# A change to a kernel

A Trainium2 kernel in raw Bass. Each change is traced through the code before it is run; then its result is given, and at the end why.

## The inputs

From the reference program:

~~~python
D_MODEL = 2048
BATCH = 1
SEQ = 256
DEPTH = 2
HEAD_DIM = 128
ROT_DIM = HEAD_DIM // 4
ROPE_THETA = 500000.0
NORM_EPS = 1e-6
DIL_GROUPS = ((128, 1), (512, 4), (2048, 16))
A_SLOTS = D_MODEL // 512
A_HEADS = A_SLOTS * len(DIL_GROUPS)
A_WIDTH = A_SLOTS * HEAD_DIM
B_Q_HEADS = D_MODEL // 256
B_KV_HEADS = B_Q_HEADS // 4
B_HALF_WINDOW = 128
B_WIDTH = B_Q_HEADS * HEAD_DIM
C_HEADS = D_MODEL // 256
C_DK = 128
C_DV = 128
C_WIDTH = C_HEADS * C_DV
C_CHUNK = 64
N_BRANCHES = 3
SPLIT_SIZES = (
    3 * A_HEADS * HEAD_DIM,
    A_WIDTH,
    B_Q_HEADS * HEAD_DIM,
    B_KV_HEADS * HEAD_DIM,
    B_KV_HEADS * HEAD_DIM,
    B_WIDTH,
    C_HEADS * C_DK,
    C_HEADS * C_DK,
    C_HEADS * C_DK,
    C_HEADS * C_DV,
    C_WIDTH,
    N_BRANCHES * D_MODEL,
)
IN_COLS = sum(SPLIT_SIZES)
kernel_name = "hybrid_dilated_window_hgrn2_encoder"
_drawn_inputs = setup_inputs
def setup_inputs(seed: int = 0) -> dict:
    key = jax.random.key(seed)
    ks = jax.random.split(key, 12)
    f32 = jnp.float32
    def dense(k, shape, fan_in):
        return jax.random.normal(k, shape, f32) * (fan_in ** -0.5)
    return {
        "x": jax.random.normal(ks[0], (BATCH, SEQ, D_MODEL), f32),
        "pre_norm": 1.0 + 0.05 * jax.random.normal(ks[1], (DEPTH, D_MODEL), f32),
        "post_norm": 1.0 + 0.05 * jax.random.normal(ks[2], (DEPTH, D_MODEL), f32),
        "w_in": dense(ks[3], (DEPTH, D_MODEL, IN_COLS), D_MODEL),
        "sink_logits": 0.5 * jax.random.normal(ks[4], (DEPTH, B_Q_HEADS), f32),
        "hgrn_lower_bounds": 0.5 * jax.random.normal(ks[5], (DEPTH, C_HEADS * C_DK), f32),
        "hgrn_norm": 1.0 + 0.05 * jax.random.normal(ks[6], (DEPTH, C_WIDTH), f32),
        "w_branch_a": dense(ks[7], (DEPTH, A_WIDTH, D_MODEL), A_WIDTH),
        "w_branch_b": dense(ks[8], (DEPTH, B_WIDTH, D_MODEL), B_WIDTH),
        "w_branch_c": dense(ks[9], (DEPTH, C_WIDTH, D_MODEL), C_WIDTH),
        "w_out": dense(ks[10], (DEPTH, D_MODEL, D_MODEL), D_MODEL),
    }
def setup_inputs(seed=0):
    import zlib
    import numpy as np
    out = dict(_drawn_inputs(seed))
    spreads = {}
    factors = {'sink_logits': 8.0}
    for name, (base, spread) in spreads.items():
        noise = np.random.default_rng([zlib.crc32(name.encode()), seed]).standard_normal(out[name].shape)
        drawn = base * np.exp(spread * noise) if base else spread * noise
        out[name] = __import__('jax').numpy.asarray(drawn.astype(out[name].dtype))
    for name, factor in factors.items():
        out[name] = (out[name] * factor).astype(out[name].dtype)
    return out
~~~

## The kernel

This version passes the check below. Parts that the changes do not touch are left out, as marked.

~~~python
from collections import namedtuple
from contextlib import ExitStack
import numpy as np
import concourse.bass as bass
from concourse import mybir
ALU = mybir.AluOpType
ACT = mybir.ActivationFunctionType
AX = mybir.AxisListType
F32 = mybir.dt.float32
F32R = mybir.dt.float32r
BF16 = mybir.dt.bfloat16
U8 = mybir.dt.uint8
P = 128
D = 2048
T = 256
MT = T // P
DEPTH = 2
KT = D // P
CW = 512
QK = 4
TILE = QK * CW
EPS = 1e-6
HD = 128
ROT = HD // 4
HALF = ROT // 2
THETA = 500000.0
SCALE = float(HD) ** -0.5
NEG = -1e30
GROUPS = ((128, 1), (512, 4), (2048, 16))
NG = len(GROUPS)
assert GROUPS[0][1] == 1 and all(dil % MT == 0 for _, dil in GROUPS[1:])
A_COLS = T + (NG - 1) * P
MASK_COLS = A_COLS + T
SLOTS = D // 512
BQ = D // 256
BKV = BQ // 4
BWIN = 128
CH = D // 256
LEVELS = 8
TINY = 1e-18
LN_TINY = float(-np.log(TINY))
CHUNKS = [("rope_qa", g, KT) for g in range(NG)] + [("rope_ka", g, KT) for g in range(NG)]
# ... lines 43 to 50 left out
STEP_OF = []
STEPS = []
# ... lines 53 to 55 left out
NSTEPS = len(STEPS)
OUT0 = len(CHUNKS) - 4
STEPS[STEP_OF[OUT0]:STEP_OF[OUT0 + 2]] = [(OUT0 + i, q) for i in range(2) for q in range(3)] + [(OUT0, 3), (OUT0 + 1, 3)]
ENDS = {_s: _c for _s, (_c, _q) in enumerate(STEPS) if _q == CHUNKS[_c][2] // QK - 1}
def end_of(kind, i):
    c = [n for n, x in enumerate(CHUNKS) if x[:2] == (kind, i)][0]
    return STEP_OF[c] + CHUNKS[c][2] // QK - 1
TURNED = [c for c, x in enumerate(CHUNKS) if x[0].startswith("rope") or x[0] in ("c_q", "c_zf", "c_zb")]
ROPED = [c for c in TURNED if CHUNKS[c][0].startswith("rope")]
MERGES = [c for c, x in enumerate(CHUNKS) if x[0].startswith("merge")]
A_UNITS = SLOTS * MT
B_UNITS = BKV * MT
UNITS = [end_of("v_a", NG - 1) + 2 + 2 * u for u in range(A_UNITS)]
UNITS += [end_of("rope_kv", 0) + 5 + 2 * u for u in range(B_UNITS)]
TURN_A = UNITS[A_UNITS - 1] + 9
TURN_B = [UNITS[-1] + 6, UNITS[-1] + 8]
REC = [TURN_B[1] + 2 + 15 * u for u in range(4)]
FIRST_LEVEL = 7
TILE_COLS = 32
BLOCK_AT = {2: (-3, -2, -1, 0), 6: (-3, -2, -1, 0), 7: (0,)}
KEEPS_AHEAD = {4: (1,), 5: (2,)}
KEEPS_BEHIND = {3: (-1, 0), 7: (3, 4), 8: (5, 6)}
Z_A_END = end_of("z_a", 3)
TURN_C = [REC[0] + 20, REC[1] + 19, REC[3] + 5, REC[3] + FIRST_LEVEL + 12]
SPLIT_C = [REC[3] + 1, REC[3] + 3, TURN_C[2] + 2, TURN_C[3] + 2]
assert SPLIT_C[0] > Z_A_END + 1
LANDING = 4
ROUNDED = 3
assert NSTEPS % LANDING == 0
SP_EXTRA = TURN_C[3] + 3 + LANDING
assert TURN_C[3] + 2 < end_of("z_c", 0) and SP_EXTRA + 6 < STEP_OF[CHUNKS.index(("out", 0, KT))]
APART_AT = 6
MASKS_AT = 7
PART_AT = [10, 12, 14, 16]
TOTAL = DEPTH * NSTEPS
assert STEP_OF[1] == LANDING and NSTEPS - STEP_OF[OUT0 + 3] == LANDING
X_TILES = [(0, 0), (1, 0), (0, 1), (1, 1), (2, 0), (2, 1), (3, 0), (3, 1)]
X_LAST = [(p, m) for m in range(MT) for p in range(4)]
WARM = 11
SILUS = [c for c, x in enumerate(CHUNKS) if x[0].startswith("gate") or x[0] == "c_q"]
SPLIT = 1280
PIECE = D // 4
PARAMS = KT + CH + BQ + DEPTH * CH + 1
def build(nc, W, X, X_TURNED, CONST, MASKS, LMASKS, PAR, POST, OUT):
    out_v = OUT.rearrange("b (m p) d -> p (b m) d", p=P)
    x_v = X.rearrange("b (m p) d -> p (b m) d", p=P)
    with ExitStack() as ctx:
        def sb(name, shape, dt=F32):
            return ctx.enter_context(nc.sbuf_tensor(name, shape, dt))
        def sem(name):
            return ctx.enter_context(nc.semaphore(name))
# ... lines 107 to 126 left out
        probsT = wide[:, 1028:2052]
        scores_a = [scores[:, b * A_COLS:(b + 1) * A_COLS] for b in range(2)]
        probsT_a = [probsT[:, b * A_COLS:(b + 1) * A_COLS] for b in range(2)]
        const = sb("const", [P, P + MT * ROT * 2])
        par = sb("par", [P, PARAMS])
        masks = sb("masks", [P, MT, MASK_COLS], BF16)
        lmasks = sb("lmasks", [P, LEVELS - 1, P], U8)
        lbs = sb("lbs", [P, 8, CH])
        small = sb("small", [P, 64])
        small2 = sb("small2", [P, 64])
        half_neg = sb("half_neg", [P, 1])
        warm = sb("warm", [P, P])
        extra = sb("extra", [P, 4, 512])
        def piece(at, shape, dt=F32):
            n = int(np.prod(shape))
            v = arena[:, at * K1 // 4: at * K1 // 4 + n]
            if len(shape) == 2:
                return v.rearrange("p (a b) -> p a b", b=shape[1])
            if len(shape) == 3:
                return v.rearrange("p (a b c) -> p a b c", b=shape[1], c=shape[2])
            return v
# ... lines 148 to 160 left out
        PI = piece(40, [2, 512])
        RX = piece(44, [2, 512])
        EQ = piece(48, [4, 512])
        S_diag = piece(56, [4, P])
# ... lines 165 to 204 left out
        acc = [ctx.enter_context(nc.psum_tensor(f"acc{i}", [P, MT * CW], F32)) for i in range(2)]
        side = [ctx.enter_context(nc.psum_tensor(f"side{i}", [P, MT * CW], F32)) for i in range(2)]
        accv = [a[:, :].rearrange("p (m c) -> p m c", m=MT) for a in acc]
        def acc_of(layer, c):
            return (layer + c) % 2
# ... lines 210 to 219 left out
        masks_landed = sem("masks_landed")
# ... lines 221 to 224 left out
        pe_step = sem("pe_step")
        dve_chain, pool_chain = sem("dve_chain"), sem("pool_chain")
        names = """acc_free0 acc_free1 x_landed
            x_squared x_rstd_ready apart_landed x_turned xT_hi_ready xT_ready
            staged roped turned tanhed scored masked probs probs_turned probs_copied attended
            normed branch_turned branch_hi branch_lo lb_ready rec_prep rec_exp logs_ready mixed grams
            decays scanned kept taken rec_out rec_squared rec_rstd_ready rec_y gated summed out_half out_squared out_summed
            out_rstd x_new parted_hi parted_lo""".split()
        PerLayer = namedtuple("PerLayer", names)
        of_layer = [PerLayer(*[sem(f"{n}_{layer}") for n in names]) for layer in range(DEPTH)]
        flat = lambda v: v.rearrange("p h t -> p (h t)")
        turns = [(TURN_A, gate_a, 4, aT_hi[:, :, :], aT_lo[:, :, :], None, flat(ab_turned))]
        for r in range(2):
# ... lines 238 to 248 left out
        TURN_AT = {t[0]: n for n, t in enumerate(turns)}
        def split_at(s):
            return SPLIT_C.index(s) + 3 if s in SPLIT_C else TURN_AT.get(s - 2) if s - 2 not in TURN_C else None
# ... lines 252 to 264 left out
        def halves(v, level):
            w = v.rearrange("p (n two l) -> p n two l", two=2, l=1 << level)
            return w[:, :, 0, :], w[:, :, 1, :]
        def apart(v):
            return v.rearrange("p (t m) -> p m t", m=MT)
        def unit(u):
            if u < A_UNITS:
                h, m = divmod(u, MT)
                q = [apart(qaT[:, g * SLOTS + h, :])[:, m] for g in range(NG)]
                k = [apart(kaT[:, g * SLOTS + h, :]) for g in range(NG)]
                return q, [k[0]] + [v[:, m] for v in k[1:]], m
            kv, m = divmod(u - A_UNITS, MT)
            q = [qbT[:, 4 * kv + i, m * P:(m + 1) * P] for i in range(4)]
            return q, [kbT[:, kv, :]] * 4, m
        def key_tiles(u):
            if u < A_UNITS:
                return [(t * P, 0, t) for t in range(MT)] + [(T + (g - 1) * P, g, u % MT) for g in range(1, NG)]
            return [(257 * i + t * P, i, t) for i in range(4) for t in range(MT)]
        LAST = len(UNITS) - 1
        def attended_at(u):
            return UNITS[u] + (5 if u < A_UNITS or u == LAST else 3)
        def rec_views(u):
            g, j = u // 2, 2 * (u % 2)
            flat = lambda v: v[:, j:j + 2, :].rearrange("p h t -> p (h t)")
            return flat(cq[g]), cz_both[g][:, :, j * T:(j + 2) * T], cv[g], gate_c[g], 4 * g + j, j
        def grams_at(s):
            last = [(u, s - 1 - REC[u] - FIRST_LEVEL) for u in range(4)]
            return [(u, l + i) for u, l in last if l in BLOCK_AT for i in BLOCK_AT[l]]
        def keys(l):
            return (EQ[:, 1], EQ[:, 2], wide[:, 512:1024], extra[:, 3], extra[:, 0])[(l + 1) % 5]
        def decayed_q(l):
            return (S_off_flat, EQ[:, 3], extra[:, 1], extra[:, 2])[l % 4]
        def gram_bank(l):
            n = (l + 1) % 4
            return side[n // 2][:, n % 2 * 512:n % 2 * 512 + 512]
        def met(l, part):
            of = part * TILE_COLS
            if l == LEVELS - 2:
                return of, (1 - of // 64) * 64, 64
            if l == LEVELS - 3:
                return of, (part ^ 1) * TILE_COLS, TILE_COLS
            return of, of, TILE_COLS
        def crossed(v, first, apart_by, level, step=1):
            w = v.rearrange("p a b -> p (a b)") if len(v.shape) == 3 else v
            n, length = 512 >> (level + 1), 1 << level
            at = w[:, first:first + 1]
            return bass.AP(at.tensor, at.offset, [at.ap[0], [apart_by, 2], [2 * length, n], [step, length]])
        def parted(dst, src, i):
            cols = slice(4 * i, 4 * i + 4)
            return (dst[:, cols, :].rearrange("p k (m t) -> p k m t", m=MT),
                    src[:, cols, :].rearrange("p k (t m) -> p k m t", m=MT).bitcast(F32))
        def tile_of(v, tile):
            p, m = tile
            return v[:, m, p * PIECE:(p + 1) * PIECE]
        def x_bank(n):
            return side[n % 4 // 2][:, n % 2 * 512:n % 2 * 512 + 512]
        def turn_x(pe, S, n):
            p, m = X_TILES[n]
            if n >= 4:
                pe.wait_ge(S.xT_ready, 4 * (n - 3))
            for i in range(4):
                k = 4 * p + i
                ins = pe.transpose(x_bank(n)[:, i * P:(i + 1) * P], x_sb[:, m, k * P:(k + 1) * P], ident)
            ins.then_inc(S.x_turned, 1)
        def split_x_hi(act, S, n):
            p, m = X_TILES[n]
            act.wait_ge(S.x_turned, n + 1)
            for i in range(4):
                k = 4 * p + i
                act.activation(xT_hi[:, k, m * P:(m + 1) * P], x_bank(n)[:, i * P:(i + 1) * P], ACT.Copy,
                               scale=pre_gain[:, k:k + 1]).then_inc(S.xT_hi_ready, 1)
        def split_x_lo(dve, S, n):
            p, m = X_TILES[n]
            cols = slice(m * P, (m + 1) * P)
            dve.wait_ge(S.xT_hi_ready, 4 * n + 4)
            for i in range(4):
                k = 4 * p + i
                dve.scalar_tensor_tensor(out=xT_lo[:, k, cols], in0=x_bank(n)[:, i * P:(i + 1) * P],
                                         scalar=pre_gain[:, k:k + 1], in1=xT_hi[:, k, cols].bitcast(F32),
                                         op0=ALU.mult, op1=ALU.subtract).then_inc(S.xT_ready, 1)
        def half_tile(g, n):
            return W[g][n * P // 2:(n + 1) * P // 2].rearrange("a (b c) -> (a b) c", b=2)
        def first_gain(p, i):
            return x_turned_in[:, p, QK * T + i:QK * T + i + 1]
        def split_first_hi(act, p):
            act.wait_ge(x_turned_landed[p], 16)
            for i in range(QK):
                act.activation(xT_hi[:, QK * p + i, :], x_turned_in[:, p, i * T:(i + 1) * T], ACT.Copy,
                               scale=first_gain(p, i)).then_inc(of_layer[0].xT_hi_ready, 1)
        def split_first_lo(dve, p):
            for i in range(QK):
                k = QK * p + i
                dve.wait_ge(of_layer[0].xT_hi_ready, k + 1)
                dve.scalar_tensor_tensor(out=xT_lo[:, k, :], in0=x_turned_in[:, p, i * T:(i + 1) * T],
                                         scalar=first_gain(p, i), in1=xT_hi[:, k, :].bitcast(F32), op0=ALU.mult,
                                         op1=ALU.subtract).then_inc(of_layer[0].xT_ready, 1)
        def times_landed(g):
            return g // LANDING + (g % LANDING >= 2)
        def w_hi_of(act, g):
            return act.activation(w_hi[:, g % ROUNDED, :], raw[:, g % LANDING, :], ACT.Copy)
        def w_lo_of(eng, g, cols):
            return eng.tensor_tensor(w_lo[:, g % LANDING, cols], raw[:, g % LANDING, cols], w_hi[:, g % ROUNDED, cols].bitcast(F32),
                                     ALU.subtract)
        DVE_COLS, POOL_COLS = slice(0, SPLIT), slice(SPLIT, TILE)
        def evacuated(eng, S, c):
            if c in TURNED:
                eng.wait_ge(S.staged, TURNED.index(c) + 1)
            else:
                eng.wait_ge((S.acc_free0, S.acc_free1)[c % 2], len([x for x in range(c % 2, c + 1, 2) if x not in TURNED]))
        with nc.Block() as block:
            @block.sync
            def _(sp):
                def weights(g):
                    sp.dma_start(raw[:, g % LANDING, :], W[g]).then_inc(w_landed[g % LANDING], 16)
                def x_turned_of(p):
                    sp.dma_start(x_turned_in[:, p, :], X_TURNED[p]).then_inc(x_turned_landed[p], 16)
                def x_of(m):
                    sp.dma_start(x_sb[:, m, :], x_v[:, m, :]).then_inc(x_in[m], 16)
                def store(layer, order, n):
                    sp.wait_ge(of_layer[layer].x_new, n + 1)
                    sp.dma_start(tile_of(out_v, order[n]), tile_of(x_sb, order[n])).then_inc(x_stored, 16)
                x_turned_of(0)
                sp.dma_start(raw[:, 0, 2 * CW:], half_tile(0, 1)).then_inc(w0_landed[1], 16)
                x_turned_of(1)
                for n in range(2):
                    cols = slice(2 * n * CW, 2 * (n + 1) * CW)
                    sp.dma_start(raw[:, 1, cols], half_tile(1, n)).then_inc(w1_landed[n], 16)
                x_turned_of(2)
                weights(2)
                x_turned_of(3)
                sp.dma_start(par[:, :], PAR[0]).then_inc(par_landed, 16)
                sp.dma_start(const[:, :], CONST).then_inc(const_landed, 16)
                weights(3)
                x_of(0)
                for layer in range(DEPTH):
                    S = of_layer[layer]
                    for s in range(NSTEPS):
                        g = layer * NSTEPS + s + LANDING
                        if g < TOTAL:
                            sp.wait_ge(pe_step, g - LANDING + 1)
                            weights(g)
                        if layer == 0 and s == 0:
                            x_of(1)
                        if layer == 0 and s == 1:
                            sp.dma_start(y[:, 0, 0:MT * MASK_COLS], MASKS).then_inc(masks_landed, 16)
                        if layer == 0 and s == 2:
                            sp.dma_start(y[:, 1, 0:(LEVELS - 1) * P], LMASKS).then_inc(masks_landed, 16)
                        if s == APART_AT:
                            sp.wait_ge(S.x_rstd_ready, 1)
                            for i in range(MT):
                                part = slice(i * P // MT, (i + 1) * P // MT)
                                for m in range(MT):
                                    sp.dma_start(apart_pair[part, m], rstd_pair[m:P:MT, i]).then_inc(S.apart_landed, 16)
                        if layer and s == 0:
                            for n in range(6, 8):
                                store(layer - 1, X_TILES, n)
                        p = s + LANDING - SP_EXTRA
                        if 0 <= p < 4:
                            if p == 0:
                                sp.wait_ge(S.branch_lo, 7)
                                if layer:
                                    sp.wait_ge(x_stored, 128 * layer)
                            cols = slice(p * PIECE, (p + 1) * PIECE)
                            sp.dma_start(x_sb[:, :, cols], (out_v if layer else x_v)[:, :, cols]).then_inc(S.x_landed, 16)
                        if p == 4:
                            sp.dma_start(post_gain, POST[layer].partition_broadcast(P)).then_inc(S.x_landed, 16)
                            if layer + 1 < DEPTH:
                                sp.dma_start(par[:, :], PAR[layer + 1]).then_inc(par_landed, 16)
                    if layer + 1 < DEPTH:
                        for n in range(6):
# ... lines 435 to 439 left out
            def _(pool):
                count = [0]
                def link(ins):
                    count[0] += 1
                    ins.then_inc(pool_chain, 1)
                    pool.wait_ge(pool_chain, count[0])
                def lo(g):
                    pool.wait_ge(hi_ready, g)
                    w_lo_of(pool, g, POOL_COLS).then_inc(lo_pool, 1)
                def power(dst, src, mean):
                    n = src.shape[1]
                    link(pool.tensor_scalar(dst, src, mean, EPS, ALU.mult, ALU.add))
                    return pool.tensor_tensor(dst, dst, half_neg[:, :].broadcast_to([P, n]), ALU.pow)
                pool.memset(half_neg[:, :], -0.5)
                pool.memset(out_sq[:, :, 4:5], EPS).then_inc(eps_ready, 1)
                for layer in range(DEPTH):
                    S = of_layer[layer]
# ... lines 457 to 499 left out
            def _(act):
                def hi(g):
                    act.wait_ge(w_landed[g % LANDING], 16 * times_landed(g))
                    if g >= ROUNDED:
                        act.wait_ge(pe_step, g - ROUNDED + 1)
                    w_hi_of(act, g).then_inc(hi_ready, 1)
                def out_square(layer, i, m):
                    c = OUT0 + i
                    of_it = of_layer[layer]
                    act.activation(stage[:, m, :], accv[acc_of(layer, c)][:, m, :], ACT.Square, scale=D ** -0.5,
                                   accum_out=out_sq[:, m, i:i + 1]).then_inc(of_it.out_squared, 1)
                def x_square(S, m):
                    act.activation(wide[:, 0:D], x_sb[:, m, :], ACT.Square,
                                   accum_out=x_sumsq[:, m:m + 1]).then_inc(S.x_squared, 1)
                def scaled(dst, src, func, scale, done=None):
                    for m in range(MT):
                        ins = act.activation(dst[:, m], src[:, m], func, scale=scale[:, m:m + 1])
                    if done is not None:
                        ins.then_inc(done, 1)
# ... lines 519 to 521 left out
                for layer in range(DEPTH):
                    S = of_layer[layer]
# ... lines 524 to 562 left out
                    for s in range(3, NSTEPS):
# ... lines 564 to 661 left out
                        for u in range(4):
                            d = s - REC[u]
                            head = rec_views(u)[4]
                            if d == 1:
# ... lines 666 to 671 left out
                                act.wait_ge(S.rec_exp, 5 * u + 1)
                                act.activation(EQ[:, 0:2], EQ[:, 0:2], ACT.Exp, scale=-1.0).then_inc(S.rec_exp, 1)
                                act.wait_ge(S.rec_exp, 5 * u + 2)
                                act.activation(EQ[:, 2:4], EQ[:, 0:2], ACT.Ln, bias=1.0).then_inc(S.rec_exp, 1)
                            if d == 3:
                                act.wait_ge(S.rec_prep, 2 * u + 1)
                                act.activation(EQ[:, 2:4], PI, ACT.Exp)
                                act.activation(EQ[:, 0:2], RX, ACT.Exp, scale=-1.0).then_inc(S.rec_exp, 1)
                            if d == 5:
                                act.wait_ge(S.rec_prep, 2 * u + 2)
# ... lines 682 to 687 left out
                            if 0 <= l < LEVELS:
                                if l == 0:
                                    act.wait_ge(S.logs_ready, u + 1)
                                else:
                                    if l >= 4:
                                        act.wait_ge(S.grams, (LEVELS + 1) * u + l - 3)
                                    act.wait_ge(S.scanned, (LEVELS - 1) * u + l)
                                n, L = 512 >> (l + 1), 1 << l
                                act.activation(crossed(keys(l), 0, L, l), crossed(RX, 0, 512 + L, l), ACT.Exp, scale=-1.0)
                                act.wait_ge(S.mixed, (LEVELS + 1) * u + l + 1)
                                act.activation(crossed(EQ[:, 0], 0, L, l), crossed(PI, 0, 512 + L, l),
                                               ACT.Exp).then_inc(S.decays, 1)
                            if d == FIRST_LEVEL + 8:
                                act.wait_ge(S.grams, (LEVELS + 1) * (u + 1))
                                act.activation(S_off_flat, gram_bank(LEVELS - 1), ACT.Copy).then_inc(S.taken, 1)
                            if d == FIRST_LEVEL + 10:
                                act.wait_ge(S.rec_out, u + 1)
                                for i in range(4):
                                    ins = act.activation(wide[:, i * P:(i + 1) * P], side[1][:, i * P:(i + 1) * P], ACT.Square,
                                                         scale=0.5, accum_out=rec_sq[:, i:i + 1])
                                ins.then_inc(S.rec_squared, 1)
                    act.wait_ge(S.out_half, 1)
                    act.wait_ge(S.out_squared, 6)
                    out_square(layer, 3, 0)
                    if layer + 1 < DEPTH:
                        hi((layer + 1) * NSTEPS + 1)
                    else:
                        act.wait_ge(pe_step, TOTAL)
                        act.wait_ge(S.out_squared, 7)
                        out_square(layer, 3, 1)
            @block.vector
            def _(dve):
                count = [0]
                def link(ins):
                    count[0] += 1
                    ins.then_inc(dve_chain, 1)
                    dve.wait_ge(dve_chain, count[0])
                def lo(g):
                    dve.wait_ge(hi_ready, g)
                    w_lo_of(dve, g, DVE_COLS).then_inc(lo_dve, 1)
                def out_scaled(layer, i, m):
                    c = OUT0 + i
                    return dve.tensor_tensor(y[:, m, i * CW:(i + 1) * CW], accv[acc_of(layer, c)][:, m],
                                             post_gain[:, i * CW:(i + 1) * CW], ALU.mult)
                def out_chunk(layer, i):
                    S = of_layer[layer]
                    dve.wait_ge(S.branch_turned, 8 + i)
                    for m in range(MT):
                        dve.wait_ge(S.out_squared, 2 * i + m + 1)
                        ins = out_scaled(layer, i, m)
                    ins.then_inc((S.acc_free0, S.acc_free1)[(OUT0 + i) % 2], 1)
                def out_sum(S, m):
                    dve.wait_ge(S.out_squared, 7 + m)
                    dve.tensor_reduce(sumsq[:, m:m + 1], out_sq[:, m, :], AX.X, ALU.add).then_inc(S.out_summed, 1)
                def renew(layer, tile):
                    S, (p, m) = of_layer[layer], tile
                    dve.wait_ge(S.out_rstd, m + 1)
                    if p < 3 or m == 1 or layer + 1 < DEPTH:
                        evacuated(dve, S, OUT0 + p)
                    dve.scalar_tensor_tensor(out=tile_of(x_sb, tile), in0=tile_of(y, tile), scalar=rstd[:, m:m + 1],
                                             in1=tile_of(x_sb, tile), op0=ALU.mult, op1=ALU.add).then_inc(S.x_new, 1)
# ... lines 749 to 762 left out
                def rope(c, n):
                    dve.wait_ge(S.staged, TURNED.index(c) + 1)
                    st = stage[:, :, 0:n * HD].rearrange("p m (h d) -> p m h d", d=HD)
                    ta = ropes[:, 0, 0:MT * n * ROT].rearrange("p (m h r) -> p m h r", m=MT, h=n)
                    tb = ropes[:, 1, 0:MT * n * ROT].rearrange("p (m h r) -> p m h r", m=MT, h=n)
                    wide_ = lambda v, w: v[:, :, None, :].broadcast_to([P, MT, n, w])
                    dve.tensor_tensor(ta, st[:, :, :, 0:ROT], wide_(cosT, ROT), ALU.mult)
                    dve.tensor_tensor(tb[:, :, :, 0:HALF], st[:, :, :, HALF:ROT], wide_(sinT[:, :, 0:HALF], HALF), ALU.mult)
                    link(dve.tensor_tensor(tb[:, :, :, HALF:ROT], st[:, :, :, 0:HALF], wide_(sinT[:, :, HALF:ROT], HALF),
                                           ALU.mult))
                    dve.tensor_tensor(st[:, :, :, 0:ROT], ta, tb, ALU.add).then_inc(S.roped, 1)
                def turn_blocks(dst, src, blocks):
                    for b in blocks:
                        ch, pos = slice(b // 4 * 32, b // 4 * 32 + 32), slice(b % 4 * 32, b % 4 * 32 + 32)
                        ins = dve.transpose(dst[ch].rearrange("p h (m t) -> p m h t", m=MT)[:, :, :, pos],
                                            src[pos].rearrange("p m (h d) -> p m h d", d=HD)[:, :, :, ch])
                    return ins
                def turn_probs(b, blocks):
                    by_tile = lambda v: v.rearrange("p (n k) -> p n k", k=P)
                    for block in blocks:
                        keys_, queries = slice(block // 4 * 32, block // 4 * 32 + 32), slice(block % 4 * 32, block % 4 * 32 + 32)
                        ins = dve.transpose(by_tile(probsT_a[b][keys_])[:, :, queries],
                                            by_tile(scores_a[b][queries])[:, :, keys_])
                    return ins
                def turn_last_probs(blocks):
                    by_head = lambda v: v.rearrange("p (i k) -> p i k", i=4)[:, :, 0:T].rearrange("p i (t k) -> p i t k", k=P)
                    by_tile = lambda v: v.rearrange("p (i t q) -> p i t q", i=4, q=P)
                    for block in blocks:
                        keys_, queries = slice(block // 4 * 32, block // 4 * 32 + 32), slice(block % 4 * 32, block % 4 * 32 + 32)
                        ins = dve.transpose(by_tile(probsT[keys_])[:, :, :, queries], by_head(scores[queries])[:, :, :, keys_])
                    return ins
                def keep(u, l):
                    dve.wait_ge(S.grams, (LEVELS + 1) * u + l + 2)
                    src = gram_bank(l).rearrange("p (b t) -> p b t", t=P)
                    if l < 0:
                        ins = dve.tensor_copy(S_diag, src)
                    else:
                        dve.wait_ge(S.kept, LEVELS * u + l + 1)
                        ins = dve.copy_predicated(S_diag, lmasks[:, l:l + 1, :].broadcast_to([P, 4, P]), src)
                    ins.then_inc(S.kept, 1)
                def turn_chunk(c, blocks):
                    kind, i, _ = CHUNKS[c]
                    n = 2 if kind == "rope_kv" else 4
                    if kind in ("c_q", "c_zf", "c_zb"):
                        dve.wait_ge(S.branch_turned, 1)
                        dst = {"c_q": cq[i], "c_zf": cz[i][0], "c_zb": cz[i][1]}[kind]
                    else:
                        dst = {"rope_qa": qaT, "rope_ka": kaT, "rope_qb": qbT, "rope_kv": kbT}[kind][:, n * i:n * i + n]
                    ins = turn_blocks(dst, stage[:, :, 0:n * HD], blocks)
                    if 15 in blocks:
                        ins.then_inc(S.turned, 1)
                dve.memset(warm[:, :], 0.0).then_inc(warm_ready, 1)
                for layer in range(DEPTH):
                    S = of_layer[layer]
# ... lines 817 to 835 left out
                    else:
                        B = of_layer[layer - 1]
# ... lines 838 to 857 left out
                    for s in range(3, NSTEPS):
# ... lines 859 to 861 left out
                            lower_bounds()
                        if layer == 0 and s == MASKS_AT:
                            dve.wait_ge(masks_landed, 32)
                            dve.tensor_copy(masks[:, :, :].rearrange("p m c -> p (m c)"),
                                            y[:, 0, 0:MT * MASK_COLS])
                        if layer == 0 and s == MASKS_AT + 1:
                            dve.tensor_copy(lmasks[:, :, :].rearrange("p l c -> p (l c)"), y[:, 1, 0:(LEVELS - 1) * P])
                        if s in PART_AT:
                            dst, src = parted(xP_lo, xT_lo, PART_AT.index(s))
                            dve.tensor_copy(dst, src).then_inc(S.parted_lo, 1)
                        for u in range(4):
                            d = s - REC[u]
                            q, z, _, gate, head, j = rec_views(u)
                            nine = (LEVELS + 1) * u
                            if d == 2:
# ... lines 877 to 881 left out
                                link(ins)
                                dve.tensor_scalar(z, PI, LN_TINY, 0.0, ALU.add, ALU.min).then_inc(S.rec_prep, 1)
                            if d == 4:
                                dve.wait_ge(S.rec_exp, 5 * u + 4)
                                dve.tensor_scalar(EQ[:, 2:4], EQ[:, 2:4], TINY, None, ALU.max).then_inc(S.rec_prep, 1)
                                for h in range(2):
                                    cols = slice(h * T, (h + 1) * T)
                                    dve.tensor_scalar(q[:, cols], q[:, cols], one_lb[:, head + h:head + h + 1], None, ALU.mult)
                                dve.tensor_tensor(keys(-1), EQ[:, 0], EQ[:, 1], ALU.add).then_inc(S.mixed, 1)
                            if d == 6:
                                dve.wait_ge(S.rec_exp, 5 * u + 5)
                                for h in range(2):
                                    cols = slice(h * T, (h + 1) * T)
                                    ins = dve.scalar_tensor_tensor(out=PI[:, :, cols], in0=z[:, :, cols],
                                                                   scalar=lb_tiny[:, head + h:head + h + 1],
                                                                   in1=EQ[:, 2:4, cols], op0=ALU.mult, op1=ALU.add)
                                ins.then_inc(S.logs_ready, 1)
                            l = d - FIRST_LEVEL
                            for n in KEEPS_AHEAD.get(l, ()):
                                keep(u, n)
                            if 0 <= l < LEVELS:
                                if l == 0 and u:
                                    dve.wait_ge(S.rec_out, u)
                                if l >= 4:
                                    dve.wait_ge(S.grams, nine + l - 2)
                                dve.wait_ge(S.decays, LEVELS * u + l + 1)
                                dve.tensor_tensor(decayed_q(l), q, EQ[:, 0], ALU.mult).then_inc(S.mixed, 1)
                            for n in KEEPS_BEHIND.get(l, ()):
                                keep(u, n)
                            if d == FIRST_LEVEL + 11:
                                dve.wait_ge(S.rec_rstd_ready, u + 1)
                                evacuated(dve, S, CHUNKS.index(("gate_c", u // 2, KT)))
                                for h in range(2):
                                    for m in range(MT):
                                        i = h * MT + m
                                        part = gate[:, m, (j + h) * HD:(j + h + 1) * HD]
                                        ins = dve.scalar_tensor_tensor(out=part, in0=side[1][:, i * P:(i + 1) * P],
                                                                       scalar=rec_rstd[:, i:i + 1], in1=part,
                                                                       op0=ALU.mult, op1=ALU.mult)
                                ins.then_inc(S.rec_y, 1)
                        for u, s0 in enumerate(UNITS):
                            b = u % 2
# ... lines 924 to 1077 left out
            def _(pe):
                def mm(out, a, b, start=True, stop=True):
                    return pe.matmul(out, a, b, start=start, stop=stop)
# ... lines 1081 to 1127 left out
                def renewed(layer, n):
                    pe.wait_ge(of_layer[layer - 1].x_new, n + 1)
                    turn_x(pe, of_layer[layer], n)
# ... lines 1131 to 1151 left out
                def last_two_steps():
# ... lines 1153 to 1156 left out
                    hi_pass(b, by_tile, [0])
                    lo_pass(b, [0]).then_inc(S.out_half, 1)
                    hi_pass(a, by_tile[4:], [1])
                    lo_pass(a, [1]).then_inc(pe_step, 1)
# ... lines 1161 to 1165 left out
                        renewed(layer + 1, 1)
                def level_grams(s):
                    for u, l in grams_at(s):
                        q = rec_views(u)[0]
                        n = (LEVELS + 1) * u + l + 1
                        pe.wait_ge(S.mixed, n + 1)
                        if l >= 3:
                            pe.wait_ge(S.kept, LEVELS * u + l - 2)
                        elif u:
                            pe.wait_ge(S.kept, LEVELS * u)
                            pe.wait_ge(S.taken, u)
                        if n == 0:
                            pe.wait_ge(S.branch_lo, 3)
                        if l == 1 and u:
                            pe.wait_ge(S.rec_y, u)
                        dst = gram_bank(l)
                        qq = q if l < 0 else decayed_q(l)
                        for b in range(4):
                            at = b * P
                            if l == LEVELS - 1:
                                h, st = divmod(b, 2)
                                to = h * T + (1 - st) * P
                                ins = mm(dst[:, at:at + P], keys(l)[:, at:at + P], qq[:, to:to + P])
                                continue
                            for part in range(P // TILE_COLS):
                                of, to, n_to = met(l, part)
                                ins = mm(dst[of:of + TILE_COLS, at + to:at + to + n_to],
                                         keys(l)[:, at + of:at + of + TILE_COLS], qq[:, at + to:at + to + n_to])
                        ins.then_inc(S.grams, 1)
                def rec_outs(s):
                    for u in range(4):
                        _, _, v, _, _, j = rec_views(u)
                        if s == REC[u] + FIRST_LEVEL + 9:
                            pe.wait_ge(S.kept, LEVELS * (u + 1))
                            pe.wait_ge(S.taken, u + 1)
                            evacuated(pe, S, CHUNKS.index(("c_v", u // 2, KT)))
                            if u:
                                pe.wait_ge(S.rec_y, u)
                            for h in range(2):
                                for tt in range(MT):
                                    i = h * MT + tt
                                    o = side[1][:, i * P:(i + 1) * P]
                                    mm(o, S_diag[:, i], v[:, tt, (j + h) * HD:(j + h + 1) * HD], stop=False)
                                    ins = mm(o, S_off[:, h * MT + 1 - tt], v[:, 1 - tt, (j + h) * HD:(j + h + 1) * HD],
                                             start=False)
                            ins.then_inc(S.rec_out, 1)
                pe.wait_ge(warm_ready, 1)
                for _ in range(WARM):
                    mm(side[1][:, 512:512 + P], warm[:, :], warm[:, :])
                for layer in range(DEPTH):
                    S = of_layer[layer]
# ... lines 1217 to 1267 left out
def constants():
# ... lines 1269 to 1280 left out
    mask_rows = []
    for m in range(MT):
        rows = slice(m * P, (m + 1) * P)
        a = [v[apart][:, apart][rows] for v in masks[:NG]]
        mask_rows.append(np.concatenate([a[0]] + [v[:, rows] for v in a[1:]] + [masks[NG][rows]], 1))
    masks = np.concatenate(mask_rows, 1)
    p = np.arange(P)
    levels = [((p[:, None] >> (l + 1)) == (p[None, :] >> (l + 1))) & ((p[:, None] >> l) != (p[None, :] >> l))
              for l in range(LEVELS - 1)]
    lmasks = np.stack(levels, 1).astype(np.float32).reshape(P, -1)
    return const, np.ascontiguousarray(masks), np.ascontiguousarray(lmasks)
def tiles(w):
    k, n = w.shape
    return w.reshape(k // (P * QK), QK, P, n // CW, CW).transpose(3, 0, 2, 1, 4)
W_IN_ORDER = [0, 1, 2, 3, 4, 5, 6, 7, 8, 9, 13, 14, 10, 11, 12, 15, 17, 19, 21, 23, 16, 18, 20, 22, 24]
def stream_of(w_in, w_a, w_b, w_c, w_out):
    t = tiles(w_in)
    parts = [t[c] for c in W_IN_ORDER]
    for b, w in enumerate((w_a, w_b, w_c)):
        z = tiles(w)
        for j in range(4):
            parts += [t[25 + 4 * b + j], z[j]]
    out = tiles(w_out)
    parts += [out[0, :3], out[1, :3], out[0, 3:], out[1, 3:], out[2], out[3]]
    return np.concatenate(parts, 0).reshape(NSTEPS, P, TILE)
def kernel(x, pre_norm, post_norm, w_in, sink_logits, hgrn_lower_bounds, hgrn_norm, w_branch_a, w_branch_b,
# ... lines 1307 to 1310 left out
        np.asarray(a) for a in (x, pre_norm, post_norm, w_in, sink_logits, hgrn_lower_bounds, hgrn_norm, w_branch_a,
                                w_branch_b, w_branch_c, w_out))
    const, masks, lmasks = constants()
# ... lines 1314 to 1326 left out
    aps = [nc.dram_tensor(n, a.shape, mybir.dt.from_np(a.dtype), kind="ExternalInput").ap() for n, a in arrays.items()]
    out = nc.dram_tensor("x_out", x.shape, F32, kind="ExternalOutput").ap()
# ... lines 1329 to 1332 left out
~~~

## The check

Each version is built for the chip and then run in the instruction-level simulator with its race detector on. The run must end, and the outputs must be finite and agree with the reference within bounds. A version can fail by a data race, a semaphore race, a deadlock, NaN or inf, wrong values, a read of memory that it has not written, or a refusal by the build. The simulator fills memory that was never written with NaN and refuses most reads of bytes that still belong to an earlier tile.

## Change 1, to the kernel above

~~~diff
--- before.py
+++ after.py
@@ -72,9 +72,10 @@
 REC = [TURN_B[1] + 2 + 15 * u for u in range(4)]
 FIRST_LEVEL = 7
 TILE_COLS = 32
+NARROW = 5
 BLOCK_AT = {2: (-3, -2, -1, 0), 6: (-3, -2, -1, 0), 7: (0,)}
-KEEPS_AHEAD = {4: (1,), 5: (2,)}
-KEEPS_BEHIND = {3: (-1, 0), 7: (3, 4), 8: (5, 6)}
+KEEPS_BEHIND = {3: (-1, 0, 1, 2), 7: (3, 4)}
+KEEPS = 7
 Z_A_END = end_of("z_a", 3)
 TURN_C = [REC[0] + 20, REC[1] + 19, REC[3] + 5, REC[3] + FIRST_LEVEL + 12]
 SPLIT_C = [REC[3] + 1, REC[3] + 3, TURN_C[2] + 2, TURN_C[3] + 2]
@@ -130,7 +131,8 @@
         const = sb("const", [P, P + MT * ROT * 2])
         par = sb("par", [P, PARAMS])
         masks = sb("masks", [P, MT, MASK_COLS], BF16)
-        lmasks = sb("lmasks", [P, LEVELS - 1, P], U8)
+        lmasks = sb("lmasks", [P, NARROW, TILE_COLS], U8)
+        S_narrow = sb("S_narrow", [P, 4, TILE_COLS])
         lbs = sb("lbs", [P, 8, CH])
         small = sb("small", [P, 64])
         small2 = sb("small2", [P, 64])
@@ -228,7 +230,7 @@
             x_squared x_rstd_ready apart_landed x_turned xT_hi_ready xT_ready
             staged roped turned tanhed scored masked probs probs_turned probs_copied attended
             normed branch_turned branch_hi branch_lo lb_ready rec_prep rec_exp logs_ready mixed grams
-            decays scanned kept taken rec_out rec_squared rec_rstd_ready rec_y gated summed out_half out_squared out_summed
+            decays scanned kept spread taken rec_out rec_squared rec_rstd_ready rec_y gated summed out_half out_squared out_summed
             out_rstd x_new parted_hi parted_lo""".split()
         PerLayer = namedtuple("PerLayer", names)
         of_layer = [PerLayer(*[sem(f"{n}_{layer}") for n in names]) for layer in range(DEPTH)]
@@ -295,8 +297,12 @@
         def decayed_q(l):
             return (S_off_flat, EQ[:, 3], extra[:, 1], extra[:, 2])[l % 4]
         def gram_bank(l):
-            n = (l + 1) % 4
-            return side[n // 2][:, n % 2 * 512:n % 2 * 512 + 512]
+            if l == LEVELS - 1:
+                return side[0][:, 0:512]
+            if l == LEVELS - 2:
+                return side[1][:, 0:256]
+            return side[0][:, (l + 1) * P:(l + 2) * P]
+        decays = side[1][:, 512:1024]
         def met(l, part):
             of = part * TILE_COLS
             if l == LEVELS - 2:
@@ -408,7 +414,7 @@
                         if layer == 0 and s == 1:
                             sp.dma_start(y[:, 0, 0:MT * MASK_COLS], MASKS).then_inc(masks_landed, 16)
                         if layer == 0 and s == 2:
-                            sp.dma_start(y[:, 1, 0:(LEVELS - 1) * P], LMASKS).then_inc(masks_landed, 16)
+                            sp.dma_start(y[:, 1, 0:NARROW * TILE_COLS], LMASKS).then_inc(masks_landed, 16)
                         if s == APART_AT:
                             sp.wait_ge(S.x_rstd_ready, 1)
                             for i in range(MT):
@@ -695,9 +701,21 @@
                                 n, L = 512 >> (l + 1), 1 << l
                                 act.activation(crossed(keys(l), 0, L, l), crossed(RX, 0, 512 + L, l), ACT.Exp, scale=-1.0)
                                 act.wait_ge(S.mixed, (LEVELS + 1) * u + l + 1)
-                                act.activation(crossed(EQ[:, 0], 0, L, l), crossed(PI, 0, 512 + L, l),
+                                act.activation(crossed(decays, 0, L, l), crossed(PI, 0, 512 + L, l),
                                                ACT.Exp).then_inc(S.decays, 1)
                             if d == FIRST_LEVEL + 8:
+                                if u:
+                                    act.wait_ge(S.rec_out, u)
+                                act.wait_ge(S.grams, (LEVELS + 1) * u + LEVELS)
+                                for part in range(4):
+                                    of, to, n = met(LEVELS - 3, part)
+                                    src = gram_bank(LEVELS - 3)[of:of + TILE_COLS].rearrange("p (b t) -> p b t", t=n)
+                                    act.activation(S_diag[of:of + TILE_COLS, :, to:to + n], src, ACT.Copy)
+                                for half in range(2):
+                                    of, to, n = met(LEVELS - 2, 2 * half)
+                                    src = gram_bank(LEVELS - 2)[of:of + n].rearrange("p (b t) -> p b t", t=n)
+                                    ins = act.activation(S_diag[of:of + n, :, to:to + n], src, ACT.Copy)
+                                ins.then_inc(S.spread, 1)
                                 act.wait_ge(S.grams, (LEVELS + 1) * (u + 1))
                                 act.activation(S_off_flat, gram_bank(LEVELS - 1), ACT.Copy).then_inc(S.taken, 1)
                             if d == FIRST_LEVEL + 10:
@@ -793,13 +811,19 @@
                     return ins
                 def keep(u, l):
                     dve.wait_ge(S.grams, (LEVELS + 1) * u + l + 2)
-                    src = gram_bank(l).rearrange("p (b t) -> p b t", t=P)
-                    if l < 0:
-                        ins = dve.tensor_copy(S_diag, src)
+                    src = gram_bank(l).rearrange("p (b t) -> p b t", t=TILE_COLS)
+                    n = KEEPS * u + l + 1
+                    if l >= 0:
+                        dve.wait_ge(S.kept, n)
+                        dve.copy_predicated(S_narrow[:, :, :], lmasks[:, l:l + 1, :].broadcast_to([P, 4, TILE_COLS]), src).then_inc(S.kept, 1)
                     else:
-                        dve.wait_ge(S.kept, LEVELS * u + l + 1)
-                        ins = dve.copy_predicated(S_diag, lmasks[:, l:l + 1, :].broadcast_to([P, 4, P]), src)
-                    ins.then_inc(S.kept, 1)
+                        dve.tensor_copy(S_narrow[:, :, :], src).then_inc(S.kept, 1)
+                    if l == NARROW - 1:
+                        dve.wait_ge(S.kept, n + 1)
+                        for part in range(4):
+                            of = slice(part * TILE_COLS, (part + 1) * TILE_COLS)
+                            ins = dve.tensor_copy(S_diag[of, :, of], S_narrow[of, :, :])
+                        ins.then_inc(S.kept, 1)
                 def turn_chunk(c, blocks):
                     kind, i, _ = CHUNKS[c]
                     n = 2 if kind == "rope_kv" else 4
@@ -865,7 +889,7 @@
                             dve.tensor_copy(masks[:, :, :].rearrange("p m c -> p (m c)"),
                                             y[:, 0, 0:MT * MASK_COLS])
                         if layer == 0 and s == MASKS_AT + 1:
-                            dve.tensor_copy(lmasks[:, :, :].rearrange("p l c -> p (l c)"), y[:, 1, 0:(LEVELS - 1) * P])
+                            dve.tensor_copy(lmasks[:, :, :].rearrange("p l c -> p (l c)"), y[:, 1, 0:NARROW * TILE_COLS])
                         if s in PART_AT:
                             dst, src = parted(xP_lo, xT_lo, PART_AT.index(s))
                             dve.tensor_copy(dst, src).then_inc(S.parted_lo, 1)
@@ -897,15 +921,13 @@
                                                                    in1=EQ[:, 2:4, cols], op0=ALU.mult, op1=ALU.add)
                                 ins.then_inc(S.logs_ready, 1)
                             l = d - FIRST_LEVEL
-                            for n in KEEPS_AHEAD.get(l, ()):
-                                keep(u, n)
                             if 0 <= l < LEVELS:
                                 if l == 0 and u:
                                     dve.wait_ge(S.rec_out, u)
                                 if l >= 4:
                                     dve.wait_ge(S.grams, nine + l - 2)
                                 dve.wait_ge(S.decays, LEVELS * u + l + 1)
-                                dve.tensor_tensor(decayed_q(l), q, EQ[:, 0], ALU.mult).then_inc(S.mixed, 1)
+                                dve.tensor_tensor(decayed_q(l), q, decays, ALU.mult).then_inc(S.mixed, 1)
                             for n in KEEPS_BEHIND.get(l, ()):
                                 keep(u, n)
                             if d == FIRST_LEVEL + 11:
@@ -1169,14 +1191,16 @@
                         q = rec_views(u)[0]
                         n = (LEVELS + 1) * u + l + 1
                         pe.wait_ge(S.mixed, n + 1)
-                        if l >= 3:
-                            pe.wait_ge(S.kept, LEVELS * u + l - 2)
+                        if l == LEVELS - 1:
+                            pe.wait_ge(S.kept, KEEPS * u + 4)
+                        elif u and l <= 2:
+                            pe.wait_ge(S.kept, KEEPS * u)
+                            pe.wait_ge(S.taken, u)
                         elif u:
-                            pe.wait_ge(S.kept, LEVELS * u)
-                            pe.wait_ge(S.taken, u)
+                            pe.wait_ge(S.spread, u)
                         if n == 0:
                             pe.wait_ge(S.branch_lo, 3)
-                        if l == 1 and u:
+                        if l == LEVELS - 2 and u:
                             pe.wait_ge(S.rec_y, u)
                         dst = gram_bank(l)
                         qq = q if l < 0 else decayed_q(l)
@@ -1189,14 +1213,15 @@
                                 continue
                             for part in range(P // TILE_COLS):
                                 of, to, n_to = met(l, part)
-                                ins = mm(dst[of:of + TILE_COLS, at + to:at + to + n_to],
+                                ins = mm(dst[of:of + TILE_COLS, b * n_to:(b + 1) * n_to],
                                          keys(l)[:, at + of:at + of + TILE_COLS], qq[:, at + to:at + to + n_to])
                         ins.then_inc(S.grams, 1)
                 def rec_outs(s):
                     for u in range(4):
                         _, _, v, _, _, j = rec_views(u)
                         if s == REC[u] + FIRST_LEVEL + 9:
-                            pe.wait_ge(S.kept, LEVELS * (u + 1))
+                            pe.wait_ge(S.kept, KEEPS * (u + 1))
+                            pe.wait_ge(S.spread, u + 1)
                             pe.wait_ge(S.taken, u + 1)
                             evacuated(pe, S, CHUNKS.index(("c_v", u // 2, KT)))
                             if u:
@@ -1284,9 +1309,8 @@
         a = [v[apart][:, apart][rows] for v in masks[:NG]]
         mask_rows.append(np.concatenate([a[0]] + [v[:, rows] for v in a[1:]] + [masks[NG][rows]], 1))
     masks = np.concatenate(mask_rows, 1)
-    p = np.arange(P)
-    levels = [((p[:, None] >> (l + 1)) == (p[None, :] >> (l + 1))) & ((p[:, None] >> l) != (p[None, :] >> l))
-              for l in range(LEVELS - 1)]
+    p, c = np.arange(P)[:, None] % TILE_COLS, np.arange(TILE_COLS)[None, :]
+    levels = [((p >> (l + 1)) == (c >> (l + 1))) & ((p >> l) != (c >> l)) for l in range(NARROW)]
     lmasks = np.stack(levels, 1).astype(np.float32).reshape(P, -1)
     return const, np.ascontiguousarray(masks), np.ascontiguousarray(lmasks)
 def tiles(w):
~~~

### Trace

1. The hunks, in order.
- Constants: `NARROW = 5`; `KEEPS_BEHIND = {3: (-1, 0, 1, 2), 7: (3, 4)}`; `KEEPS = 7`; `KEEPS_AHEAD` goes.
- Buffers: `lmasks` becomes [P,5,32] U8; `S_narrow` [P,4,32] F32 is new.
- Semaphores: `spread` is added per layer.
- `gram_bank`: levels -1..5 take 128-column slices of `side[0]`; level 6 takes `side[1][:, 0:256]`; level 7 takes `side[0][:, 0:512]`. `decays` is `side[1][:, 512:1024]`.
- sync: the LMASKS load has 160 columns.
- scalar: `decays` is written instead of `EQ[:, 0]`; at `FIRST_LEVEL + 8` new copies write `S_diag` from levels 5 and 6 and increment `spread`.
- vector: `keep` works on `S_narrow`, then spreads it after level 4; the mask copy shrinks; the ahead keeps go; the multiply reads `decays`.
- tensor: new waits on `kept`, `taken`, `spread` and `rec_y`; packed destinations; `rec_outs` waits on `KEEPS * (u + 1)` and `spread`.
- `constants`: masks modulo 32.

2. Masks and load. `levels` gives five [128,32] arrays, stacked to [128,160], which equals `NARROW * TILE_COLS`. Row p modulo 32 against column c gives the sibling-block pattern at level l within a 32-block. `lmasks` is written at `MASKS_AT + 1`, after the wait on `masks_landed` 32 at `MASKS_AT`. How LMASKS is declared is in the unseen part of `kernel`; it is built from the arrays' shapes. The shapes agree.

3. Banks. `side[i]` is [P,1024] fp32, 4096 bytes, two 2 KiB banks. Level -1 takes columns 0:128, level 0 128:256, level 1 256:384, level 2 384:512: all in `side[0]` bank 0. Level 3 takes 512:640, level 4 640:768, level 5 768:896: all in `side[0]` bank 1. Level 6 is in `side[1]` bank 0, level 7 in `side[0]` bank 0, `decays` in `side[1]` bank 1. Before, levels -1,0,1,2 had four separate banks, and 3,4,5,6 again four.

4. Packed matmul destinations. For levels up to 4, `met` gives `of = to`, n_to 32, so destination columns b*32..b*32+32 on partitions of..of+32: four b fill 128 columns. Level 5: to = (part^1)*32, 32 wide, again 128. Level 6: 64 wide, 4*64 = 256. Each matmul starts its own group and nothing accumulates across them, so a cleared written-bit harms none.

5. Is `S_diag` fully covered? The `S_narrow` spread writes [of, :, of], the diagonal 32-blocks. Level 5 writes the sibling 32-block: part 0 columns 32:64, part 1 0:32, part 2 96:128, part 3 64:96. Level 6: half 0 gives partitions 0:64, columns 64:128; half 1 gives partitions 64:128, columns 0:64. Every element is written once, source view [n,4,n] matching. Values are right.

6. Counts of `kept`. u=0: keep(-1) gives 1, level 0 waits 1 and gives 2, ..., level 4 waits 5, gives 6, waits n+1 = 6, then the spread gives 7. u=1: level -1 gives 8, level 0 waits 8. Last u=3: ends at 28 = `KEEPS * 4`. `rec_outs` waits 7(u+1). PE level 7 waits 7u+4, which is keep(2) done. All agree, and no wait looks ahead: the keeps of -1..2 at d=10 need grams that PE issues at step d=10 after `mixed` 9u+4, which vector posts just before its keeps. No cycle there.

7. Operand legality. `dve.tensor_tensor(decayed_q(l), q, decays, ALU.mult)` has one PSUM input; ACT's write to `decays` is fp32. `copy_predicated` reads one PSUM source. The partition starts of the quadrant copies are 0/32/64/96 alike on both sides. Legal.

8. `decays` reuse. ACT writes level l after `S.mixed` 9u+l+1, the count posted by vector's multiply of level l-1; vector reads after `S.decays` 8u+l+1. For u>0, level 0 waits 9u+1, after all of the previous unit's multiplies. Every element of 512 is written across the two halves by `crossed` on level 0. Gram levels never touch `side[1]` bank 1. Whether an earlier attention or turn user of that bank is finished before ACT's first write rests on omitted lines; left open.

9. Does the block -1..2 keep its writer and reader apart? `BLOCK_AT[2]` makes PE at d=10 run levels -1, 0, 1, 2 in one go, each with `ins.then_inc(S.grams, 1)`. PE's waits inside the block at u=0 are only `S.mixed` 1, 2, 3, 4 (and `branch_lo`); at u>0 also `kept` 7u and `taken` u, both about the previous unit. Vector at d=10 waits `decays` 8u+4, multiplies, then `keep(u, -1)` with `dve.wait_ge(S.grams, (LEVELS + 1) * u + l + 2)`, u=0: 1. So vector may read `side[0][:, 0:128]` as soon as level -1 is done, while PE writes level 0 at columns 128:256 of the same bank, on the same four quadrants. Does any line hold vector until grams 4? Its ACT chain does not: level 3 of ACT waits `scanned` and `mixed` 4, and the grams wait exists only for `l >= 4`. Does any line hold PE's level 0 until keep(-1)? The new waits do not. Nothing orders the pair.

10. Are disjoint columns enough? The Trainium skill's PSUM page says a TensorE write and a VectorE read in one bank and quadrant at once raise a collision, disjoint columns included, with readers mostly getting wrong data. The old banks made the per-level count sufficient; the packed ones do not. The surrounding code also respects the bank rule: `split_x_lo` waits `4 * n + 4`, all four ACT reads of the bank.

11. Second block: at d=14 PE runs 3,4,5,6. keep(3) waits grams 9u+5 while PE may be writing levels 4 and 5 in `side[0]` bank 1; keep(4) waits 9u+6 against level 5. The same fault.

12. ACT against vector: at d=15 ACT waits grams 9u+8 and reads level 5 in bank 1. Vector's keep(3)/keep(4) of d=14 read that bank, and ACT waits on no `kept`. Two readers on different engines also collide per bank. Unordered.

13. Remaining reuse. Level 7 in bank 0 waits `kept` 7u+4, so keeps -1..2 have finished; ACT meanwhile reads other banks. Level 6 waits `rec_y` u before overwriting the `rec_outs` bank, and `rec_outs` waits `spread` u+1. `S_diag` writes by ACT wait `rec_out` u; vector waits it at level 0. `S_narrow` is same-engine, chained by `kept`. These close.

14. Weighing. Arithmetic, masks, counts and coverage hold, so wrong values or a hang are not indicated by data flow. The unordered same-bank pair of step 9 is met first, in unit 0 of layer 0, and steps 11 and 12 repeat it in every unit. The expected outcome is a race report on a PSUM bank between PE's level 0..2 grams and vector's keep of level -1. The main doubt is whether timing must actually overlap for the detector to speak.

Verdict before the run: it fails with a data race (chance of passing: 15 in 100).

### Result

The version failed with a data race.

~~~text
PsumBankConflict: PSUM bank conflict (core 0): DVE READ(side0) and the earlier PE WRITE(side0) both use PSUM bank 4, partitions 0-31, and nothing orders them: the earlier instruction is PE instruction #2352 and engine DVE is only synchronized with PE instructions through #2331.
Prior Instruction I-10453 :  PE Matmult out=[dt.float32@side0_set+288:[[1024, 32], [1, 32]]] in=[dt.float32@arena_49_set+13952:[[19456, 128], [1, 32]], dt.float32@wide_set+640:[[2052, 128], [1, 32]]] start_tensor_calc=True stop_tensor_calc=True tile_size=(128, 32) tile_position=(0, 0) 
Current Instruction I-5192 : DVE TensorCopy wait:S[grams_0]>=1 out=[dt.float32@S_narrow_set:[[128, 128], [1, 128]]] in=[dt.float32@side0_set:[[1024, 128], [1, 128]]]  update:S[kept_0]++1
~~~

## Trying a fix

Steps 9 and 10 found it: PE #2352 writes `side0` column 288, level 1 with `b` 1 and `part` 0, while DVE's `S[grams_0]>=1` covers only level -1, through #2331. A repair needs waits for the bank's last gram, and step 12's ACT reads ordered too.

~~~diff
--- before.py
+++ after.py
@@ -708,4 +708,5 @@
                                     act.wait_ge(S.rec_out, u)
                                 act.wait_ge(S.grams, (LEVELS + 1) * u + LEVELS)
+                                act.wait_ge(S.kept, KEEPS * (u + 1))
                                 for part in range(4):
                                     of, to, n = met(LEVELS - 3, part)
@@ -811,5 +812,5 @@
                     return ins
                 def keep(u, l):
-                    dve.wait_ge(S.grams, (LEVELS + 1) * u + l + 2)
+                    dve.wait_ge(S.grams, (LEVELS + 1) * u + (4 if l <= 2 else 7))
                     src = gram_bank(l).rearrange("p (b t) -> p b t", t=TILE_COLS)
                     n = KEEPS * u + l + 1
~~~

Counts 9u+4 and 9u+7 mark the last grams in the two banks of `side[0]`. Both blocks' inputs are posted before the keeps, so no cycle appears. ACT's wait for 7(u+1) follows both keeps and the spread, which wait on nothing later from ACT. The main risk is `decays`: ACT now writes bank 1 of `side[1]` from level 0, and a turn or split in left-out lines may still use it, likely near `TURN_C[2]`. Chance of passing: 66 in 100.

The patched version passed the check.

The run confirms that the two waits together clear the reported conflict and raise no deadlock; the patched version was not run on a chip. The patch cures the fault, and gives up the overlap of the keeps with the later grams of their block in the same bank. The try's "mark the last grams in the two banks" is too wide: 9u+4 marks the last of the first block in bank 0, which level 7 writes later, at 9u+9, after its own wait for `kept` 7u+4. ACT's wait for 7(u+1) includes the spread, though 7u+6, after `keep(u, 4)`, would order the bank reads. No run tested either wait alone. The forecast's risk for `decays` was a guess at left-out lines, and no objection came.

## Why change 1 failed

The deciding rule is the one that the Trainium skill's PSUM page gives: two engines must be kept apart by bank and quadrant, not by address, and reads against reads count too. Before the change, levels -1, 0, 1 and 2 had four banks, and level 3 waited for `kept` before it reused the first. A chip could be harmed too: overlapping accesses raise `PSUM_COLLISION` and mostly give a reader wrong data.

The trace in hindsight. Step 9 decided it and step 10 supplied the rule; the message names level 1, inside the forecast "level 0..2". Step 6 is false in "`mixed` 9u+4, which vector posts just before its keeps": the level 2 multiply posts 9u+4 at d=9, and the one before the keeps at d=10 posts 9u+5. Step 8's "posted by vector's multiply of level l-1" fails for l = 0, where the `keys(-1)` add posts 9u+1. Steps 11 and 12 name further unordered pairs in the code; the failing run reached neither, and the patched version orders both. Step 14's doubt is settled: the message objects that nothing orders the pair. Step 8's question about earlier users of the `decays` bank rested on left-out lines; the passing run raised no objection there.

To carry over. When a change packs several matmul outputs into one PSUM bank, check that each reader waits for the last write of the block into that bank and quadrant, not only for its own columns, or that the later writes wait for the reader, and that readers on two engines are ordered with each other.
